# A change to a kernel

A Trainium2 kernel in raw Bass. Each change is traced through the code before it is run; then its result is given, and at the end why.

## The inputs

From the reference program:

~~~python
D_MODEL = 1024
BATCH = 1
SEQ = 256
DEPTH = 1
ATT_HEADS = 8
ATT_KV_HEADS = 2
ATT_HEAD_DIM = 64
ATT_GROUP = ATT_HEADS // ATT_KV_HEADS
WINDOW = 128
BLOCK = 128
ML_HEADS = 4
ML_HEAD_DIM = 128
ML_CHUNK = 64
CONV_WIDTH = 4
MEM_LEN = 256
X_HEADS = 4
X_HEAD_DIM = 128
N_GROUPS = 4
EXPERTS_PER_GROUP = 8
N_EXPERTS = N_GROUPS * EXPERTS_PER_GROUP
TOP_K = 2
D_EXPERT = 512
MOE_BLOCK = 128
EPS = 1e-6
ATT_Q = ATT_HEADS * ATT_HEAD_DIM
ATT_KV = ATT_KV_HEADS * ATT_HEAD_DIM
ML_W = ML_HEADS * ML_HEAD_DIM
MIX_WIDTH = ATT_Q + ML_W
IN_SPLITS = [ATT_Q, ATT_KV, ATT_KV, 2 * ML_W, ML_W, ML_W, 2 * ML_HEADS]
IN_COLS = sum(IN_SPLITS)
IN_OFFSETS = [int(v) for v in np.cumsum(IN_SPLITS)[:-1]]
DEPTH_2 = 2
N_MIXERS = 4
D_FF = 2816
REL_BUCKETS = 32
REL_MAX_DIST = 2048
REL_HEADS = 8
A_HEADS = 8
A_HEAD_DIM = D_MODEL // A_HEADS
IDX_HEADS = 8
IDX_DIM = 64
TOPK_MAX = 256
Q_BLOCK = 128
A_IN = 3 * D_MODEL + IDX_HEADS * IDX_DIM + IDX_DIM + IDX_HEADS
B_CHUNK = 128
B_GROUPS = 8
def setup_inputs(seed=0):
    out = dict(first_inputs(seed))
    for name, value in second_inputs(seed + 1).items():
        if name != "x":
            out[name + "_2"] = value
    return out
def setup_inputs(seed=0):
    import zlib
    import numpy as np
    out = dict(_drawn_inputs(seed))
    spreads = {}
    factors = {'norm_cross': 8.0,
     'norm_mem': 4.162,
     'b_router_group': 16.131,
     'b_router_expert': 4.452,
     'b_b_in_2': 4.06,
     'b_ln_g_2': 3.416,
     'b_ln_b_2': 8.0,
     'norm_ffn': 3.106,
     'b_b_sp_2': 3.334}
    for name, (base, spread) in spreads.items():
        noise = np.random.default_rng([zlib.crc32(name.encode()), seed]).standard_normal(out[name].shape)
        drawn = base * np.exp(spread * noise) if base else spread * noise
        out[name] = __import__('jax').numpy.asarray(drawn.astype(out[name].dtype))
    for name, factor in factors.items():
        out[name] = (out[name] * factor).astype(out[name].dtype)
    return out
~~~

## The kernel

This version passes the check below. Parts that the changes do not touch are left out, as marked.

~~~python
import itertools
import numpy as np
import concourse.bass as bass
from concourse import mybir
from contextlib import ExitStack
F32 = mybir.dt.float32
F32R = mybir.dt.float32r
I32 = mybir.dt.int32
ALU = mybir.AluOpType
ACT = mybir.ActivationFunctionType
AX = mybir.AxisListType
NEG = -1.0e30
# ... lines 13 to 16 left out
PART = 2048
CONST_AT = {"ident": (0, 128), "upper": (128, 512), "eye": (640, 512), "causal": (1152, 512),
# ... lines 19 to 22 left out
LATE_AT, LATE_W = 3876, 456
# ... lines 24 to 26 left out
T = range(2)
# ... lines 28 to 60 left out
    def up(self, name):
        assert name not in self.now, name
        self.n += self.step
        self.now[name] = self.n
        return self.sem, self.step
    def at(self, name):
        assert not self.known or name in self.known, name
        return self.sem, self.known.get(name, self.step)
# ... lines 69 to 72 left out
def weight_parts():
    parts, stage = [], {}
# ... lines 75 to 114 left out
    rows, columns = ((0, 0), (512, 0)), ((0, 0), (0, 512))
# ... lines 116 to 150 left out
def split_plan(order, more_at):
    buffer, left, after, extra = {}, {}, {}, {}
# ... lines 153 to 155 left out
    for j in order:
        if j == more_at and todo:
            extra[j] = todo.pop(0)
            buffer[extra[j]], left[extra[j]] = SPLIT, None
        after[j] = None
        if buffer[j] < SPLIT and todo:
            after[j] = todo.pop(0)
            buffer[after[j]], left[after[j]] = buffer[j], j
    return buffer, left, after, extra
PLACES = {"ua": ((5672, 4096),), "ub": ((38472, 4096),), "uc": ((42568, 4096),), "ud": ((46664, 4096),),
# ... lines 166 to 171 stand in the diff
def expert_places(first, n):
    at, oldest = {}, list(OPEN)
    for x in range(n):
        some = OPEN if x < n - 20 else STEADY if x < n - len(LAST) else LAST
        at[first + x] = next(p for p in oldest if p in some)
        oldest.remove(at[first + x])
        oldest.append(at[first + x])
# ... lines 179 to 185 stand in the diff
    def __init__(self, nc, ctx, a, out, counts):
        self.nc, self.a, self.out = nc, a, out
        self.base = -(-nc.sbuf_base // 32) * 32
        self.signals, self.counts = {}, counts
# ... lines 190 to 192 left out
        self.first, self.memory, self.cross, self.moe, self.f0, self.A, self.f1, self.f2, self.B, self.f3, self.end = [
            Stage(make, n) for n in STAGES]
        self.rest = Stage(make, "rest")
        self.w_hi, self.w_lo, self.w_used = make("w_hi"), make("w_lo"), make("w_used")
        self.d = {n: make("d_" + n, 16) for n in LANDINGS}
        self.parts, self.at = weight_parts()
        first, f0 = self.at["moe"], self.at["f0"]
        place, ring = expert_places(first, f0 - first)
        place.update({i: f"w{i % RING}" for i in range(first)})
        place.update({i: ring[(i - f0) % RING] for i in range(f0, len(self.parts))})
        self.lands = place
        self.before_it, last = {}, {}
        for i in range(len(self.parts)):
            self.before_it[i] = last.get(place[i])
            last[place[i]] = i
# ... lines 208 to 213 stand in the diff
        for x in range(SPLIT):
            self.left[f0 + x] = max(i for i in self.expert if place[i] in SPLITS)
        at = self.place
        self.cst = at("cst", 0, KEPT_W)
        self.gcol = at("gcol", 1832, 128)
        self.rows = at("rows", 1960, 128)
# ... lines 220 to 223 left out
        self.XT = (at("XTh", 15912, 8, 256, dtype=F32R), at("XTl", 17960, 8, 256, dtype=F32R))
        self.wh = at("wh", 20008, SPLIT, PART, dtype=F32R)
        self.wl = at("wl", 26152, SPLIT, PART, dtype=F32R)
        self.PS = ctx.enter_context(nc.psum_tensor("PS", [128, 4096], F32))
# ... lines 228 to 230 left out
        self.ident, self.iota, self.ones = [self.const(n) for n in ("ident", "iota", "ones")]
        late = self.cst[:, CONST_AT["eye"][0]:CONST_AT["eye"][0] + LATE_W]
        self.late, self.places, self.before, self.slot = late, late[:, 0:256], late[:, 256:288], late[:, 288:296]
        self.ranks, self.odd = late[:, 296:424], late[:, 424:456]
        self.upper = self.const("upper").rearrange("p (j s) -> p j s", j=2)
# ... lines 236 to 240 left out
        self.rtab, self.mhalf, self.ss, self.rstd = tiny(8), tiny(8), tiny(2), tiny(2)
# ... lines 242 to 273 left out
        self.warm = here("warm", 20512, 128)
# ... lines 275 to 281 left out
        self.hT_ = here("hTs", 1536, 4, 128)
# ... lines 283 to 292 left out
        self.xgT = (here("xgT0", 4096, 8, 128), here("xgT1", 5120, 8, 128))
# ... lines 294 to 307 left out
        self.units = {n: [at(f"{n}{x}", o, w) for x, (o, w) in enumerate(p)] for n, p in PLACES.items()}
        self.hs = here("hs", 0, 4, 256)
        self.hr = here("hr", 1024, 4, 256)
        self.hT = (here("hTh", 2048, 22, 256, dtype=F32R), here("hTl", 7680, 22, 256, dtype=F32R))
        self.xg_ = here("xg_", 18864, 2, 1024)
        self.gain = self.xtmp.rearrange("p a b -> p (a b)")
# ... lines 314 to 319 left out
        self.w0, self.w1 = here("w0", 11136, 256), here("w1", 11392, 256)
# ... lines 321 to 327 left out
        self.bv, self.gated = here("bv", 12288, 3072), [here(f"gated{x}", 12288 + 1024 * x, 4, 256) for x in T]
        self.wst, self.wsp, self.zb = here("wst", 15360, 8, 128), here("wsp", 16384, 8, 128), here("zb", 17408, 2, 512)
        self.wsum, self.rbb, self.bcol = here("wsum", 16384, 8, 128), here("rbb", 18432, 256), here("bcol", 18688, 72)
        self.bsp, self.shift = here("bsp", 18864, 8, 128), [here(f"shift{x}", 19888 + 512 * x, 4, 128) for x in T]
        self.diagb = here("diagb", 17408, 2, 128)
        self.junke = here("junke", 0, 2, 1024)
    def place(self, name, o, *dims, dtype=F32):
# ... lines 335 to 337 left out
    def here(self, name, o, *dims, dtype=F32):
        return self.place(name, A0 + o, *dims, dtype=dtype)
    def const(self, name):
        o, n = CONST_AT[name]
        return self.cst[:, o:o + n]
    def tiny(self, n):
        o, self.tiny_at = self.tiny_at, self.tiny_at + n
        assert self.tiny_at <= 512
# ... lines 346 to 367 stand in the diff
        return self.a["wt"][self.part_at[i]:self.part_at[i + 1]].rearrange("(p n) -> p n", p=128)
    def pieces(self, i):
        n, b = self.parts[i][0] * self.parts[i][1], self.buffer[i]
        both = (self.wh[:, b, :], self.wl[:, b, :]) if b < SPLIT else self.more_a
        return [x[:, 0:n] for x in both]
    def weights(self, i):
# ... lines 374 to 398 stand in the diff
        return
    if k.left[i] is not None:
        s.wait_ge(*k.w_used.at(k.left[i]))
    s.wait_ge(*k.landing(i).at(i))
    s.activation(k.pieces(i)[0], k.raw(i), ACT.Copy).then_inc(*k.w_hi.up(i))
def split_lo(v, k, i):
    if i is None:
        return
    v.wait_ge(*k.w_hi.at(i))
    h, l = k.pieces(i)
    v.tensor_tensor(l, k.raw(i), h.bitcast(F32), ALU.subtract).then_inc(*k.w_lo.up(i))
HALVES = (slice(0, 1024), slice(1024, 2048))
def split_half_hi(s, k, i, x):
    s.wait_ge(*(k.landing(i).at(i) if x else k.d[f"half{i}"].at(i)))
    s.activation(k.pieces(i)[0][:, HALVES[x]], k.raw(i)[:, HALVES[x]], ACT.Copy).then_inc(
        *k.w_hi.up(i if x else f"half{i}"))
def split_half_lo(v, k, i, x):
    h, l = [y[:, HALVES[x]] for y in k.pieces(i)]
    v.wait_ge(*k.w_hi.at(i if x else f"half{i}"))
    v.tensor_tensor(l, k.raw(i)[:, HALVES[x]], h.bitcast(F32), ALU.subtract).then_inc(
# ... lines 419 to 423 left out
def rows_of(pe, o, xt, kx, t, w, kw, c0, c1, first, final):
    return three(pe, o, [x[:, kx, 128 * t:128 * t + 128] for x in xt], [x[:, kw, c0:c1] for x in w], first, final)
# ... lines 426 to 428 left out
def add_rows(v, k, m, name, t, nn, b, scale=None):
# ... lines 430 to 436 left out
def enter_half(pe, k, m, t, nn, h, xg=None):
# ... lines 438 to 441 left out
        mm = pe.transpose(k.bank(entry_bank(h, t, nn), 128, 128 * j), src[:, t, o:o + 128], k.ident)
    mm.then_inc(*m.pe.up(f"xt{t}.{nn}"))
def enter_tensor(pe, k, m, t, h, xg=None):
    for nn in T:
        enter_half(pe, k, m, t, nn, h, xg)
def enter_gain(v, k, m, t, nn, ready, landed=None, gain=None, xg=None, x=None):
# ... lines 448 to 453 left out
def enter_high(s, k, m, t, h, xt=None, halves=T):
    for nn in halves:
        s.wait_ge(*m.pe.at(f"xt{t}.{nn}"))
        s.activation((k.XT if xt is None else xt)[0][:, 4 * nn:4 * nn + 4, 128 * t:128 * t + 128],
                     k.bank(entry_bank(h, t, nn)).rearrange("p (k i) -> p k i", k=4), ACT.Copy).then_inc(
            *m.s.up(f"xh{t}.{nn}"))
def enter_scalar(s, k, m, t, h, ready, xg=None):
# ... lines 461 to 466 left out
        mm = pe.transpose(k.bank(2 * t + nn, 128, 128 * j), k.X[:, t, o:o + 128], k.ident)
# ... lines 468 to 475 left out
def enter_squares(s, k, m, t, ready, xg=None):
# ... lines 477 to 479 left out
def enter_low(v, k, m, t, h, xt=None, halves=T):
    for nn in halves:
        hi, lo = [x[:, 4 * nn:4 * nn + 4, 128 * t:128 * t + 128] for x in (k.XT if xt is None else xt)]
        v.wait_ge(*m.s.at(f"xh{t}.{nn}"))
        v.tensor_tensor(lo, k.bank(entry_bank(h, t, nn)).rearrange("p (k i) -> p k i", k=4), hi.bitcast(F32),
                        ALU.subtract).then_inc(*m.v.up(f"xl{t}.{nn}"))
# ... lines 486 to 488 left out
def enter_mean(v, k, m, t, ss=None, rstd=None):
    ss, rstd = (k.ss, k.rstd) if ss is None else (ss, rstd)
# ... lines 491 to 493 left out
def enter_gpsimd(g, k, m, rstd=None):
    rstd = k.rstd if rstd is None else rstd
# ... lines 496 to 502 left out
def first_rows(pe, k, m, i, h):
    def rows(t, k0, k1):
        for kk in range(k0, k1):
            mm = rows_of(pe, k.bank(4 - h + t), k.XT, kk, t, k.weights(i + kk // 4), kk % 4, 0, 512, kk == 0, kk == 7)
        return mm
# ... lines 508 to 519 left out
def deep_tail(pe, k, m, i, xt, nk, h, nxt):
    p0 = nk // 2 - 3
    for t in T:
        for p in range(p0, p0 + 3):
# ... lines 524 to 526 left out
            for nn in T:
                for j in range(2):
                    kk = 2 * p + j
# ... lines 530 to 539 left out
        for nn in T:
# ... lines 541 to 572 left out
def rows_part(pe, k, i, xt, p, nparts, jobs):
    pe.wait_ge(*k.w_lo.at(i))
    w = k.weights(i)
    for b, t, c0, c1 in jobs:
        for j in range(4):
            kk = 4 * p + j
# ... lines 579 to 584 left out
def columns_part(pe, k, m, i, p, xt, banks, name, past, some=range(4)):
    pe.wait_ge(*k.w_lo.at(i))
    w = k.weights(i)
    for c in some:
        if p == 0:
            pe.wait_ge(*past[c])
        for j in range(4):
            kk = 4 * p + j
# ... lines 593 to 604 left out
def warm(pe, k, left, right, b, n):
    for _ in range(n):
        pe.matmul(k.bank(b, 128), lhsT=left, rhs=right, start=True, stop=True)
def first_tensor(pe, k):
    m, PS, bank, XT, MT, M = k.first, k.PS, k.bank, k.XT, k.MT, k.memory
# ... lines 610 to 616 left out
        for kk in range(k0, k1):
# ... lines 618 to 641 left out
        mm = pe.matmul(bank(3, 128, 128 * t), lhsT=k.ones, rhs=k.diag[:, t, :], start=True, stop=True)
# ... lines 643 to 657 left out
        mm = pe.transpose(bank(3, 8, 256 + 8 * t), k.gT[0:8, 128 * t:128 * t + 128], k.ident[0:8, 0:8])
# ... lines 659 to 667 left out
    def turn(t, b, n0):
        for n in range(n0, n0 + 8):
            h, j = (n, 0) if t == 0 else (n // 2, n % 2)
            mm = pe.transpose(PS[:, 512 * b + 128 * (n - n0):512 * b + 128 * (n - n0 + 1)],
                              k.L[t][:, h, 128 * j:128 * j + 128], k.ident)
        mm.then_inc(*m.pe.up(f"pt{t}.{n0}"))
# ... lines 674 to 692 left out
        mm = pe.matmul(bank(7, 128, 128 * t), lhsT=k.ones, rhs=k.diagm[:, t, :], start=True, stop=True)
# ... lines 694 to 713 left out
        mm = pe.matmul(PS[0:4, 3584:3840], lhsT=nlf[:, j, :], rhs=k.upper[:, j, :], start=False, stop=j == 1)
    mm.then_inc(*m.pe.up("crow"))
    rows = [(2, 0, 0, 512), (3, 1, 0, 512)]
# ... lines 717 to 722 left out
        mm = pe.matmul(PS[:, 2048 + 256 * h:2304 + 256 * h], lhsT=k.sel[:, 128 * h:128 * h + 128], rhs=k.crow,
                       start=True, stop=True)
# ... lines 725 to 737 left out
        mm = pe.matmul(PS[:, 256 * h:256 * h + 256], lhsT=k.cv[:, h, 128:256], rhs=k.cv[:, 4 + h, :], start=True,
                       stop=True)
# ... lines 740 to 863 left out
        for nn in T:
# ... lines 865 to 877 left out
    for nn in T:
# ... lines 879 to 881 left out
    m, PS, bank, XT, M, c = k.first, k.PS, k.bank, k.XT, k.memory, k.cross
# ... lines 883 to 886 left out
        for nn in T:
# ... lines 888 to 911 left out
        for nn in T:
# ... lines 913 to 1097 left out
    enter_low(v, k, c, 1, CROSS_BANKS, halves=(0,))
    split_lo(v, k, k.after[i + 3])
    enter_low(v, k, c, 1, CROSS_BANKS, halves=(1,))
# ... lines 1101 to 1118 left out
    def low(t):
        h, l = [x[:, 0:4, 128 * t:128 * t + 128] for x in XT]
        v.wait_ge(*c.s.at(f"oh{t}"))
        v.tensor_tensor(l, bank(t).rearrange("p (h s) -> p h s", h=4), h.bitcast(F32), ALU.subtract).then_inc(
            *c.v.up(f"ol{t}"))
# ... lines 1124 to 1149 left out
        for nn in T:
# ... lines 1151 to 1153 left out
def first_scalar(s, k):
    m, PS, bank, a, XT, M, c = k.first, k.PS, k.bank, k.a, k.XT, k.memory, k.cross
# ... lines 1156 to 1285 left out
    def high(t):
        s.wait_ge(*c.pe.at(f"o{t}"))
        s.activation(XT[0][:, 0:4, 128 * t:128 * t + 128], bank(t).rearrange("p (h s) -> p h s", h=4),
                     ACT.Copy).then_inc(*c.s.up(f"oh{t}"))
# ... lines 1290 to 1294 left out
    for nn in T:
# ... lines 1296 to 1333 left out
def first_sync(sp, k):
# ... lines 1335 to 1343 left out
    ones = CONST_AT["iota"][0]
# ... lines 1345 to 1352 left out
def moe_tensor(pe, k):
    m, bank = k.moe, k.bank
# ... lines 1355 to 1371 left out
    for t, nn in ((1, 0), (1, 1), (0, 1), (0, 0)):
# ... lines 1373 to 1377 left out
    pe.wait_ge(*m.s.at("upper"))
    pe.wait_ge(*m.v.at("both"))
    for t, j in ((0, 0), (1, 0), (1, 1)):
        mm = pe.matmul(bank(0, 32, 32 * t), lhsT=k.upper_r[:, j, 128 * t:128 * t + 128], rhs=k.both[:, j, :],
                       start=False, stop=(t, j) == (1, 1))
    mm.then_inc(*m.pe.up("ranks"))
    for j in range(2):
        mm = pe.matmul(bank(1, 32), lhsT=k.upper_r[:, 0, 128:256], rhs=k.both[:, j, :], start=j == 0, stop=j == 1)
# ... lines 1386 to 1404 left out
        mm = pe.matmul(k.bank(2, 16), lhsT=k.Rk[:, q, :], rhs=k.odp[:, q, :], start=q == 0, stop=q == 3)
# ... lines 1406 to 1409 left out
        mm = pe.matmul(k.bank(3, 32), lhsT=k.Rk[:, q, :].bitcast(F32), rhs=k.odg[:, q, :], start=q == 0, stop=q == 3)
# ... lines 1411 to 1415 left out
        mm = pe.matmul(out, lhsT=k.rest_Rk[:, q, :], rhs=od[:, q], start=q == 0, stop=q == 3)
    mm.then_inc(*m.pe.up(p + "slots"))
def experts_tensor(pe, k):
    m, bank = k.moe, k.bank
    def turn_h(j):
        pe.wait_ge(*m.v.at(f"pr{j}"))
# ... lines 1422 to 1449 stand in the diff
            for t in T:
                mm = pe.matmul(bank(4 + 2 * t + nn), lhsT=k.PT[j % 2][:, 128 * t:128 * t + 128],
                               rhs=k.y[x][:, 512 * nn:512 * nn + 512], start=False, stop=(j, x) == (15, 1))
                if (j, x) == (15, 1):
                    mm.then_inc(*m.pe.up(f"c{t}.{nn}"))
        if j < 15 and nn:
            mm.then_inc(*m.pe.up(f"c{j}"))
    for j in PAIRS:
# ... lines 1458 to 1460 left out
        wide_part("gate", j, 0, 0)
# ... lines 1462 to 1465 left out
            seats_tensor(pe, k)
        wide_part("gate", j, 1, 0)
        if j:
            pe.wait_ge(*m.s.at(f"hc{j - 1}"))
# ... lines 1470 to 1475 stand in the diff
                combine(j - 1, nn)
        if j < 15:
            if j == 0:
# ... lines 1479 to 1501 stand in the diff
    rows(0, 0, 2)
    pe.wait_ge(*k.w_lo.at(i))
# ... lines 1504 to 1512 stand in the diff
    pe.wait_ge(*f.v.at("xl1.1"))
    rows(1, 4, 8).then_inc(*k.w_used.up(i + 1))
def moe_vector(v, k):
    m, bank = k.moe, k.bank
    st, wk = k.st, k.wk
    v.wait_ge(*k.d["late"].at("late"))
    for t in T:
        v.wait_ge(*m.g.at(f"rs{t}"))
        v.wait_ge(*m.pe.at(("lg0", "lg")[t]))
# ... lines 1522 to 1526 left out
    el, o1, o2 = wk[:, 1, :, :], wk[:, 2, :, :], wk[:, 3, :, :]
    def first_hit(p, ready, vals, n, hit, best, mark=ALU.is_equal):
        io, before = [x[:, 0:n].unsqueeze(1).broadcast_to([128, 2, n]) for x in (k.iota, k.before)]
        v.wait_ge(*m.v.at(ready))
# ... lines 1531 to 1549 left out
    v.scalar_tensor_tensor(el, o1, NEG, el, ALU.mult, ALU.add).then_inc(*m.v.up("el2"))
    first_hit("sec", "el2", el, 32, o2, e1)
    v.wait_ge(*m.v.at("sec"))
    v.tensor_tensor(k.both, o1, o2, ALU.add).then_inc(*m.v.up("both"))
# ... lines 1554 to 1589 left out
def slots_ranks(v, k, m, ready, ranks, out, p=""):
# ... lines 1591 to 1619 left out
def experts_vector(v, k):
    m, bank = k.moe, k.bank
# ... lines 1622 to 1625 left out
    def low(j, nn):
        o = slice(512 * nn, 512 * nn + 512)
        v.wait_ge(*m.s.at(f"yh{j}.{nn}"))
        v.scalar_tensor_tensor(k.y[1][:, o], bank(2 + nn), k.gseat[:, j:j + 1], k.y[0][:, o].bitcast(F32), ALU.mult,
                               ALU.subtract).then_inc(*m.v.up(f"yl{j}.{nn}"))
# ... lines 1631 to 1636 left out
    for j in PAIRS:
# ... lines 1638 to 1650 left out
        if j == 15:
            v.wait_ge(*k.d["gf"].at("gf"))
            v.wait_ge(*k.d["gain"].at("f0"))
            v.tensor_tensor(k.gain, k.gain, k.gfin, ALU.mult).then_inc(*m.v.up("gain"))
    f, (a, b, c) = k.f0, range(k.at["f0"], k.at["f0"] + SPLIT)
    def entered(t, nn):
        o = slice(512 * nn, 512 * nn + 512)
        v.wait_ge(*m.v.at("gain"))
        v.wait_ge(*m.pe.at(f"c{t}.{nn}"))
        v.tensor_tensor(k.xg_[:, t, o], bank(4 + 2 * t + nn), k.gain[:, o], ALU.mult).then_inc(*f.v.up(f"xg{t}.{nn}"))
    def split_low(x):
        h, l = [y[:, HALVES[x]] for y in k.pieces(a)]
        v.wait_ge(*k.w_hi.at(a if x else "f0"))
        v.tensor_tensor(l, k.raw(a)[:, HALVES[x]], h.bitcast(F32), ALU.subtract).then_inc(*k.w_lo.up(a if x else "f0"))
    low(15, 0)
# ... lines 1666 to 1681 stand in the diff
    v.wait_ge(*m.s.at("gx"))
    v.tensor_reduce(g2, k.gx, AX.X, ALU.add).then_inc(*m.v.up("gs"))
    v.wait_ge(*m.v.at("gs"))
# ... lines 1685 to 1694 left out
    m, PS = k.moe, k.PS
# ... lines 1696 to 1705 left out
def experts_scalar(s, k):
    m, bank = k.moe, k.bank
    s.wait_ge(*m.v.at("gseat"))
    def high(j, nn):
        s.wait_ge(*k.w_used.at(k.at["down", j][nn]))
        if j:
            s.wait_ge(*m.pe.at(f"c{j - 1}"))
        s.activation(k.y[0][:, 512 * nn:512 * nn + 512], bank(2 + nn), ACT.Copy,
                     scale=k.gseat[:, j:j + 1]).then_inc(*m.s.up(f"yh{j}.{nn}"))
    def turned(j):
        s.wait_ge(*m.pe.at(f"ht{j}"))
        if j:
            s.wait_ge(*k.w_used.at(k.at["down", j - 1][1]))
        s.activation(k.hT_.rearrange("p k i -> p (k i)"), bank(1), ACT.Copy).then_inc(*m.s.up(f"hc{j}"))
    for j in PAIRS:
# ... lines 1721 to 1725 left out
        s.activation(k.sg, bank(0), ACT.Silu, scale=k.rseat[:, j:j + 1]).then_inc(*m.s.up(f"si{j}"))
        if j:
            high(j - 1, 0)
            high(j - 1, 1)
        if j < 15:
            seats_first(s, k, j + 1)
    f, (a, b, c) = k.f0, range(k.at["f0"], k.at["f0"] + SPLIT)
# ... lines 1733 to 1756 stand in the diff
def experts_gpsimd(g, k):
    m = k.moe
    g.wait_ge(*k.d["toep"].at("toep"))
    load_gain(g, k, k.f0, k.a["norm_g_2"][0, 0], m.pe.at("xt15.1g"))
    g.wait_ge(*k.w_used.at(max(i for i in k.expert if k.lands[i] == "uc")))
# ... lines 1762 to 1764 left out
def rest_tensor(pe, k):
    m, bank = k.rest, k.bank
    xT = k.yr[:, 1, :]
    pe.wait_ge(*k.moe.s.at("xc0.0g"))
    pe.wait_ge(*k.moe.v.at("xc0.1g"))
    for b, e, n in ROUNDS:
# ... lines 1771 to 1781 left out
        for q in T:
            for x in T:
                pe.wait_ge(*k.d["rest_w"].at((n, q, x)))
                for j in range(4):
                    kk = 4 * x + j
# ... lines 1787 to 1803 left out
        for nn in T:
# ... lines 1805 to 1809 left out
    m, bank = k.rest, k.bank
# ... lines 1811 to 1880 left out
def rest_sync(sp, k):
    m = k.rest
    sp.wait_ge(*k.d["xn"].at("xn"))
    sp.wait_ge(*k.moe.pe.at("xt0.1g"))
    for b, e, n in ROUNDS:
        for q, name in enumerate(("gate", "up", "down")):
            for x, i in enumerate(k.at[name, e // 2]):
                if x:
                    sp.wait_ge(*m.pe.at(f"w{n}.{q}.0"))
                elif q:
                    sp.wait_ge(*m.pe.at(f"w{n}.{q - 1}.1"))
                elif n:
                    sp.wait_ge(*m.pe.at(f"w{n - 1}.2.1"))
                of = k.part_in(i).rearrange("p (k x n) -> p k x n", k=4, x=2)[:, :, e % 2, :]
                sp.dma_start(k.W0.rearrange("p (k n) -> p k n", k=4), of).then_inc(*k.d["rest_w"].up((n, q, x)))
    sp.wait_ge(*k.d["rest_yd"].at(63))
    sp.wait_ge(*m.v.at("xy1.1"))
def moe_settled(eng, k):
    eng.wait_ge(*k.moe.v.at("most"))
def moe_end_scalar(s, k):
    m = k.f0
# ... lines 1902 to 1907 stand in the diff
def moe_end_vector(v, k):
    m = k.f0
    for t in T:
# ... lines 1911 to 1922 left out
    v.tensor_tensor(k.rstd, k.ss2, k.r1, ALU.mult).then_inc(*m.v.up("rs"))
def moe_end_gpsimd(g, k):
    m = k.f0
    g.wait_ge(*m.v.at("ms"))
# ... lines 1927 to 1934 stand in the diff
        for t in T:
# ... lines 1936 to 2004 stand in the diff
def deep_step(pe, k, i, xt, p, nk, h):
    pe.wait_ge(*k.w_lo.at(i))
    w = k.weights(i)
    for t in T:
        for nn in range(2):
            for j in range(2):
                kk = 2 * p + j
                mm = rows_of(pe, k.bank(h + 2 * t + nn), xt, kk, t, w, j, 512 * nn, 512 * nn + 512, kk == 0,
# ... lines 2013 to 2015 left out
A_HEADS = ((slice(0, 8),), (slice(0, 4), slice(4, 8)))
def a_columns(pe, k, i, p, name, past, width=128):
    m = k.A
    pe.wait_ge(*k.w_lo.at(i + p))
    w = k.weights(i + p)
    for c in range(4):
        if p == 0 and past is not None:
            pe.wait_ge(*m.v.at(f"{past}.{c}"))
        for j in range(4):
            kk = 4 * p + j
# ... lines 2026 to 2030 left out
def a_tensor(pe, k, nxt):
    m, PS, XT, bank = k.A, k.PS, k.XT, k.bank
# ... lines 2033 to 2037 left out
        mm = pe.matmul(bank(3, 128, 128 * t), lhsT=k.ones, rhs=k.diag[:, t, :], start=True, stop=True)
    mm.then_inc(*m.pe.up("rb"))
    a_columns(pe, k, i + 2, 1, "qi", None)
    pe.wait_ge(*k.w_lo.at(i + 4))
    for kk in range(8):
        mm = cols_of(pe, k, 2, XT, kk, k.weights(i + 4), kk, 0, 72, kk == 0, kk == 7)
    mm.then_inc(*k.w_used.up(i + 4))
    def index(b, t, n0, n1):
        for n in range(n0, n1):
            h = head_at(n)
            lo = 64 * (h % 2)
            mm = pe.matmul(PS[:, 512 * b + A_W[t] * (n - n0):512 * b + A_W[t] * (n - n0 + 1)],
                           lhsT=k.qi[lo:lo + 64, h // 2, 128 * t:128 * t + 128],
                           rhs=(k.ki2 if lo else k.ki)[lo:lo + 64, 0:A_W[t]], start=True, stop=True)
        mm.then_inc(*m.pe.up(f"ix{t}.{n0}"))
# ... lines 2053 to 2057 left out
        mm = pe.transpose(bank(3, 8, 8 * t), k.ki[64:72, 128 * t:128 * t + 128], k.ident[64:72, 64:72])
# ... lines 2059 to 2088 left out
    def turn(t, b, n0):
        for n in range(n0, n0 + 8):
            h, j = (n, 0) if t == 0 else (n // 2, n % 2)
            mm = pe.transpose(PS[:, 512 * b + 128 * (n - n0):512 * b + 128 * (n - n0 + 1)],
                              k.La[t][:, h, 128 * j:128 * j + 128], k.ident)
        mm.then_inc(*m.pe.up(f"pt{t}.{n0}"))
# ... lines 2095 to 2120 left out
    def out(p, t):
        nn = p // 2
# ... lines 2123 to 2125 left out
        for j in range(4):
            kk = 4 * (p % 2) + j
# ... lines 2128 to 2143 left out
def a_vector(v, k, nxt):
    m, PS, XT, bank = k.A, k.PS, k.XT, k.bank
# ... lines 2146 to 2171 left out
    def index(t, n):
        h = 8 * t + head_at(n)
        if n == 0:
            v.wait_ge(*m.s.at(f"re{t}.0"))
            v.wait_ge(*m.v.at("wi"))
            v.tensor_scalar(k.sc[t], rel[t][:, 0, :], k.wi[:, h:h + 1], None, ALU.mult).then_inc(*m.v.up(f"ix{t}.0"))
            return
        if n == 4 and t:
            v.wait_ge(*m.s.at("re1.4"))
        v.wait_ge(*m.v.at(f"ix{t}.{n - 1}"))
        v.scalar_tensor_tensor(k.sc[t], rel[t][:, n, :], k.wi[:, h:h + 1], k.sc[t], ALU.mult, ALU.add).then_inc(
            *m.v.up(f"ix{t}.{n}"))
# ... lines 2184 to 2235 left out
    def logits(t, x):
        p, hs = f"{t}.{x}", A_HEADS[t][x]
# ... lines 2238 to 2246 left out
    def shares(t, x):
        p, hs = f"{t}.{x}", A_HEADS[t][x]
# ... lines 2249 to 2253 left out
    def low(t):
        h, l = [x[:, :, 128 * t:128 * t + 128] for x in XT]
        v.wait_ge(*m.s.at(f"oh{t}"))
        v.tensor_tensor(l, PS[:, 1024 * t:1024 * t + 1024].rearrange("p (h s) -> p h s", h=8), h.bitcast(F32),
                        ALU.subtract).then_inc(*m.v.up(f"ol{t}"))
# ... lines 2259 to 2275 left out
    for nn in T:
# ... lines 2277 to 2292 left out
    m, PS, XT = k.A, k.PS, k.XT
# ... lines 2294 to 2307 left out
    def high(t):
        s.wait_ge(*m.pe.at(f"o{t}"))
        s.activation(XT[0][:, :, 128 * t:128 * t + 128],
                     PS[:, 1024 * t:1024 * t + 1024].rearrange("p (h s) -> p h s", h=8), ACT.Copy).then_inc(
            *m.s.up(f"oh{t}"))
# ... lines 2313 to 2353 left out
B_BANKS = ((4, 5), (6, 7), (2, 3), (0, 1))
MIXED_AFTER = {1: (0, 1), 2: (2,), 3: (3,), 4: (4, 5)}
def b_tensor(pe, k, nxt):
    m, bank, XT = k.B, k.bank, k.XT
# ... lines 2358 to 2368 left out
        mm = pe.matmul(bank(3, 128, 128 * t), lhsT=k.ones, rhs=k.diagb[:, t, :], start=True, stop=True)
    mm.then_inc(*m.pe.up("rb"))
    for n in range(1, 6):
        jobs = [(B_BANKS[n % 4][t], t, 0, 512) for t in T]
# ... lines 2373 to 2415 left out
def b_vector(v, k, nxt):
# ... lines 2417 to 2477 left out
    def product(n):
        u = k.uT[:, 4 * n:4 * n + 4, :]
        v.wait_ge(*m.s.at(f"u{n}.3"))
        v.wait_ge(*m.v.at(f"g{n}.3"))
        v.tensor_tensor(u, u, k.gated[n % 2], ALU.mult).then_inc(*m.v.up(f"y{n}"))
    def low(n):
        h, l = [x[:, 4 * n:4 * n + 4, :] for x in k.yT]
        v.wait_ge(*m.s.at(f"yh{n}"))
        v.tensor_tensor(l, k.uT[:, 4 * n:4 * n + 4, :], h.bitcast(F32), ALU.subtract).then_inc(*m.v.up(f"yl{n}"))
# ... lines 2487 to 2533 left out
def b_scalar(s, k, nxt):
# ... lines 2535 to 2552 left out
    def high(n):
        s.wait_ge(*m.v.at(f"y{n}"))
        s.activation(k.yT[0][:, 4 * n:4 * n + 4, :], k.uT[:, 4 * n:4 * n + 4, :], ACT.Copy).then_inc(*m.s.up(f"yh{n}"))
# ... lines 2556 to 2587 left out
def tensor_program(pe, k):
    first_tensor(pe, k)
    ahead = pe.mark_branch_hint_location()
# ... lines 2591 to 2605 left out
def vector_program(v, k):
    first_vector(v, k)
    ahead = v.mark_branch_hint_location()
# ... lines 2609 to 2629 left out
    v.scalar_tensor_tensor(k.rstd[:, 1:2], k.ss2[:, 1:2], 1.0 / 1024, k.rstd[:, 1:2], ALU.mult, ALU.add).then_inc(
        *m.v.up("ms1"))
    end_rows(v, k, 1, 0, 512, "out1")
def scalar_program(s, k):
# ... lines 2634 to 2647 left out
    s.wait_ge(*k.f3.v.at("x0.1"))
    s.activation(k.junke[:, 0, :], k.X[:, 0, :], ACT.Square, accum_out=k.ss[:, 0:1]).then_inc(*m.s.up("sq0"))
    for nn, total in enumerate((k.ss, k.ss2)):
        o = slice(512 * nn, 512 * nn + 512)
        s.wait_ge(*k.f3.v.at(f"x1.{nn}"))
# ... lines 2653 to 2656 left out
    s.activation(k.xg_[:, 1, 512:1024], k.xg_[:, 1, 512:1024], ACT.Copy, scale=k.rstd[:, 1:2]).then_inc(
        *m.s.up("out1"))
    s.wait_ge(*m.s.at("out1"))
    s.dma_start(k.out[0, 128:256, 512:1024], k.xg_[:, 1, 512:1024]).then_inc(*k.d["out2"].up(0))
def gpsimd_program(g, k):
# ... lines 2662 to 2675 left out
    b_gpsimd(g, k)
    enter_gpsimd(g, k, k.f3)
    load_gain(g, k, k.end, a["final_g_2"], k.f3.v.at("xg1.1"))
# ... lines 2679 to 2691 stand in the diff
        sp.wait_ge(*k.end.v.at(f"out{t}"))
        sp.dma_start(k.out[0, 128 * t:128 * t + 128, 0:c1], k.xg_[:, t, 0:c1]).then_inc(*k.d["out"].up(t))
    sp.wait_ge(*k.d["out"].at(1))
    sp.wait_ge(*k.d["out2"].at(0))
def build(nc, a, out, counts):
    with ExitStack() as ctx:
        k = Kernel(nc, ctx, a, out, counts)
        with nc.Block() as block:
            @block.tensor
            def _(pe):
                tensor_program(pe, k)
            @block.vector
            def _(v):
                vector_program(v, k)
            @block.scalar
            def _(s):
                scalar_program(s, k)
            @block.gpsimd
            def _(g):
                gpsimd_program(g, k)
            @block.sync
            def _(sp):
# ... lines 2714 to 2734 left out
~~~

## The check

Each version is built for the chip and then run in the instruction-level simulator with its race detector on. The run must end, and the outputs must be finite and agree with the reference within bounds. A version can fail by a data race, a semaphore race, a deadlock, NaN or inf, wrong values, a read of memory that it has not written, or a refusal by the build. The simulator fills memory that was never written with NaN and refuses most reads of bytes that still belong to an earlier tile. The race detector takes semaphore waits and drains, with what follows from them, as order. Queue order serves between TensorE's matmuls and transposes, except in the row-tile case below; on another engine it does not order a compute instruction's write after an earlier compute instruction's read, whatever the distance. It also counts as data races, when nothing orders them, two engines on one PSUM bank and 32-partition quadrant, reads included; two matmuls from different row tiles of one tiling mode into one bank and quadrant; and two Pool instructions in which different Q7 cores both read or both write the same 16 partitions, the cores being counted from each operand's start partition. A wait on an engine's compute instruction covers its earlier compute instructions. Most reads of SBUF or PSUM bytes last written under another tensor's name are refused, padding included.

## Change 1, to the kernel above

~~~diff
--- before.py
+++ after.py
@@ -166,6 +166,8 @@
           "ue": ((9768, 4096),), "uf": ((13864, 2048), (50760, 2048)), "ug": ((20008, 4096),), "uh": ((24104, 4096),),
           "ui": ((28200, 4096),), "uj": ((15912, 4096),)}
 OPEN = tuple(PLACES)
+FILL = (("uf", 0), ("uc", 1), ("ua", 0), ("ua", 1), ("ub", 1), ("ub", 0), ("ue", 0), ("ug", 0), ("uh", 1), ("uc", 0),
+        ("ud", 0), ("ud", 1), ("ue", 1), ("uf", 1), ("ug", 1), ("ui", 0), ("uh", 0), ("ui", 1), ("uj", 0), ("uj", 1))
 SPLITS, LAST = ("ug", "uh", "ui"), ("ub", "ud", "uj")
 STEADY = tuple(n for n in OPEN if n not in SPLITS)
 RINGS = {"w0": "ua", "w1": "ua", "w2": "ue", "w3": "ue", "w4": "uf"}
@@ -179,7 +181,7 @@
     return at, sorted(RINGS, key=lambda p: (oldest.index(RINGS[p]), p))
 STAGES = ("first", "memory", "cross", "moe", "f0", "A", "f1", "f2", "B", "f3", "end")
 LANDINGS = ("ident", "cst", "rows", "x0", "x1", "rel", "ones", "mem", "b", "toep", "sel", "gmix", "gmem", "ga", "gl", "gc", "late", "gf", "gn", "gcn", "wr", "xn", "zero", "bt", "ki",
-            "wsp", "bsp", "bcol", "bv", "gain", "out", "out2", "w0", "half0", "half1", "ua", "ub", "uc", "ud", "ue", "uf", "uf2", "ug", "uh", "ui", "uj", "w1", "w2", "w3", "w4",
+            "wsp", "bsp", "bcol", "bv", "gain", "out", "out2", "w0", "half0", "half1", "end0", "end1", "end2", "halff", "ua", "ub", "uc", "ud", "ue", "uf", "ug", "uh", "ui", "uj", "w1", "w2", "w3", "w4",
             "rest_xg", "rest_w", "rest_yd", "rest_yy")
 A0 = 32296
 class Kernel:
@@ -208,6 +210,7 @@
             if place[i] in PLACES:
                 last.update({p: i for p in RINGS if RINGS[p] == place[i]})
         self.expert = range(first, f0)
+        self.halved = [self.at["up", 15][1], *self.at["down", 15]]
         self.part_at = [0] + list(itertools.accumulate(128 * nk * w for nk, w, _ in self.parts))
         split = [i for i in range(len(self.parts)) if i not in self.expert]
         self.buffer, self.left, self.after, self.extra = split_plan(split, self.at["a_out"])
@@ -346,22 +349,20 @@
         return self.small[:, o:o + n]
     def bank(self, b, n=512, o=0):
         return self.PS[:, b * 512 + o:b * 512 + o + n]
+    def gate_bank(self, m, h, c, t):
+        return 4 + 2 * t + c % 2 if m is self.f0 else 4 - h + 2 * (c % 2) + t
     def col(self, name, k=0, n=1):
         o = GAIN[name] + k
         return self.gcol[:, o:o + n]
     def raw(self, i):
         n, p = self.parts[i][0] * self.parts[i][1], self.lands[i]
         return self.ring[:, int(p[1]), 0:n]
-    def pieces_of(self, i):
+    def unit_half(self, i, h):
         own = self.units[self.lands[i]]
-        if len(own) == 1:
-            return [(own[0], self.part_in(i), self.d[self.lands[i]])]
-        return [(own[x], self.part_in(i)[:, PART * x:PART * x + PART], self.d[self.lands[i] + ("", "2")[x]]) for x in T]
+        return own[h] if len(own) == 2 else own[0][:, PART * h:PART * h + PART]
     def expert_rows(self, i, n, x):
-        own, o = self.units[self.lands[i]], 1024 * n + 512 * x
-        if len(own) == 1:
-            return own[0][:, o:o + 512]
-        return own[n // 2][:, o % PART:o % PART + 512]
+        o = 1024 * (n % 2) + 512 * x
+        return self.unit_half(i, n // 2)[:, o:o + 512]
     def landing(self, i):
         return self.d[self.lands[i]]
     def part_in(self, i):
@@ -374,25 +375,44 @@
         return [x.rearrange("p (k n) -> p k n", n=self.parts[i][1]) for x in self.pieces(i)]
 def wide(x, n, m):
     return x.unsqueeze(2).broadcast_to([128, n, m])
-def opened(k, place):
+def opened(k, place, h):
     m, c, co = k.first, k.cross, k.at["co"]
-    return {"ua": (k.w_lo.at(co - 2), k.w_lo.at(co - 1)), "ub": (m.s.at("hq1"), c.pe.at("xt1.1"), c.s.at("sq1")),
-            "uc": (m.pe.at("ht1"), m.v.at("kc3"), c.pe.at("qt1")), "ud": (c.pe.at("pt1"),),
-            "ue": (k.w_lo.at(co), k.w_lo.at(co + 1)), "uf": (k.w_lo.at(co - 3), c.pe.at("o1")),
-            "ug": (k.w_used.at(co),), "uh": (k.w_used.at(co + 1),), "ui": (k.w_used.at(co + 1),),
-            "uj": (k.moe.pe.at("lg"), k.w_used.at(co + 1))}[place]
+    return {"ua": ((k.w_lo.at(co - 2),), (k.w_lo.at(co - 1),)), "ub": ((m.s.at("hq1"),), (c.pe.at("xt1.1"), c.s.at("sq1"))),
+            "uc": ((c.pe.at("qt1"),), (m.pe.at("ht1"), m.v.at("kc3"))), "ud": ((c.pe.at("sc1.1"),), (c.pe.at("pt1"),)),
+            "ue": ((k.w_lo.at(co),), (k.w_lo.at(co + 1),)), "uf": ((k.w_lo.at(co - 3),), (c.pe.at("o1"),)),
+            "ug": ((k.w_used.at(co - 1),), (k.w_used.at(co),)), "uh": ((k.w_used.at(co + 1),), (k.w_used.at(co - 1),)),
+            "ui": ((k.w_used.at(co),), (k.w_used.at(co + 1),)),
+            "uj": ((k.moe.pe.at("lg"),), (k.w_used.at(co + 1),))}[place][h]
+def load_half(sp, k, i, h, signal):
+    sp.dma_start(k.unit_half(i, h), k.part_in(i)[:, PART * h:PART * h + PART]).then_inc(*signal)
+def fill_places(sp, k, some):
+    for place, h in some:
+        i = k.at["moe"] + OPEN.index(place)
+        for ready in opened(k, place, h):
+            sp.wait_ge(*ready)
+        load_half(sp, k, i, h, k.landing(i).up((i, h)))
 def load_part(sp, k, i):
     if i >= len(k.parts):
         return
     j = k.before_it[i]
     if i in k.expert:
-        for ready in (opened(k, k.lands[i]) if j is None else (k.w_used.at(j),)):
-            sp.wait_ge(*ready)
-        for to, of, landing in k.pieces_of(i):
-            sp.dma_start(to, of).then_inc(*landing.up(i))
+        sp.wait_ge(*k.w_used.at(j))
+        if i in k.halved:
+            load_half(sp, k, i, 0, k.d[f"end{k.halved.index(i)}"].up(i))
+            load_half(sp, k, i, 1, k.landing(i).up((i, 1)))
+        elif len(k.units[k.lands[i]]) == 2:
+            for h in T:
+                load_half(sp, k, i, h, k.landing(i).up((i, h)))
+        else:
+            sp.dma_start(k.units[k.lands[i]][0], k.part_in(i)).then_inc(*k.landing(i).up((i, 1)))
         return
     if j is not None:
         sp.wait_ge(*(k.w_used if j in k.expert else k.w_lo).at(j))
+    if i == k.at["f0"]:
+        for x in T:
+            sp.dma_start(k.raw(i)[:, HALVES[x]], k.part_in(i)[:, HALVES[x]]).then_inc(
+                *(k.landing(i).up(i) if x else k.d["halff"].up(i)))
+        return
     sp.dma_start(k.raw(i), k.part_in(i)).then_inc(*k.landing(i).up(i))
 def split_hi(s, k, i):
     if i is None:
@@ -1422,28 +1442,26 @@
         for x in range(4):
             mm = pe.transpose(bank(1, 128, 128 * x), k.hr_[:, 128 * x:128 * x + 128], k.ident)
         mm.then_inc(*m.pe.up(f"ht{j}"))
-    def landed(i):
-        for _, _, landing in k.pieces_of(i):
-            pe.wait_ge(*landing.at(i))
-    def wide_part(kind, j, p, b):
-        i = k.at[kind, j][p]
-        landed(i)
-        for n in range(4):
-            kk = 4 * p + n
+    def some(i, h, b, left, first, final):
+        for n in (2 * h, 2 * h + 1):
             for x in T:
                 o = slice(64 * x, 64 * x + 64)
-                mm = pe.matmul(k.PS[o, 512 * b:512 * b + 512], lhsT=k.xgT[j % 2][:, kk, o],
-                               rhs=k.expert_rows(i, n, x), start=kk == 0, stop=kk == 7)
-        mm.then_inc(*k.w_used.up(i))
+                mm = pe.matmul(k.PS[o, 512 * b:512 * b + 512], lhsT=left[:, n, o], rhs=k.expert_rows(i, n, x),
+                               start=first and n == 0, stop=final and n == 3)
+        return mm
+    def product(i, b, left, first, final):
+        if i in k.halved:
+            pe.wait_ge(*k.d[f"end{k.halved.index(i)}"].at(i))
+            some(i, 0, b, left, first, final)
+            pe.wait_ge(*k.landing(i).at((i, 1)))
+        else:
+            pe.wait_ge(*k.landing(i).at((i, 1)))
+            some(i, 0, b, left, first, final)
+        some(i, 1, b, left, first, final).then_inc(*k.w_used.up(i))
+    def wide_part(kind, j, p, b):
+        product(k.at[kind, j][p], b, k.xgT[j % 2][:, 4 * p:4 * p + 4], p == 0, p == 1)
     def down(j, nn):
-        i = k.at["down", j][nn]
-        landed(i)
-        for n in range(4):
-            for x in T:
-                o = slice(64 * x, 64 * x + 64)
-                mm = pe.matmul(k.PS[o, 512 * (2 + nn):512 * (3 + nn)], lhsT=k.hT_[:, n, o],
-                               rhs=k.expert_rows(i, n, x), start=n == 0, stop=n == 3)
-        mm.then_inc(*k.w_used.up(i))
+        product(k.at["down", j][nn], 2 + nn, k.hT_, True, True)
     def combine(j, nn):
         for x, ready in ((0, m.s.at(f"yh{j}.{nn}")), (1, m.v.at(f"yl{j}.{nn}"))):
             pe.wait_ge(*ready)
@@ -1470,6 +1488,8 @@
             for nn in T:
                 down(j - 1, nn)
         wide_part("up", j, 0, 1)
+        if j == 15:
+            continue
         if j:
             pe.wait_ge(*m.v.at(f"PT{j - 1}"))
             for nn in T:
@@ -1479,23 +1499,30 @@
                 pe.wait_ge(*m.v.at("gseat"))
             tokens_in(pe, k, j + 1)
         wide_part("up", j, 1, 1)
-    f = k.f0
+    f, i = k.f0, k.at["f0"]
+    def rows(t, k0, k1):
+        for kk in range(k0, k1):
+            mm = rows_of(pe, bank(k.gate_bank(f, 0, 0, t)), k.XT, kk, t, k.weights(i + kk // 4), kk % 4, 0, 512, kk == 0,
+                         kk == 7)
+        return mm
+    wide_part("up", 15, 1, 1)
+    pe.wait_ge(*m.v.at("PT14"))
+    combine(14, 0)
     turn_h(15)
+    combine(14, 1)
     pe.wait_ge(*m.s.at("hc15"))
     pe.wait_ge(*m.v.at("PT15"))
     down(15, 0)
-    warm(pe, k, k.ones, k.upper[:, 0, 0:128], 1, 4)
+    d = k.at["down", 15][1]
+    pe.wait_ge(*k.d["end2"].at(d))
+    some(d, 0, 3, k.hT_, True, True)
     combine(15, 0)
-    down(15, 1)
+    pe.wait_ge(*k.landing(d).at((d, 1)))
+    some(d, 1, 3, k.hT_, True, True).then_inc(*k.w_used.up(d))
     enter_half(pe, k, f, 0, 0, 0)
     enter_half(pe, k, f, 1, 0, 0)
     warm(pe, k, k.ones, k.upper[:, 0, 0:128], 1, 3)
     combine(15, 1)
-    i = k.at["f0"]
-    def rows(t, k0, k1):
-        for kk in range(k0, k1):
-            mm = rows_of(pe, bank(4 + t), k.XT, kk, t, k.weights(i + kk // 4), kk % 4, 0, 512, kk == 0, kk == 7)
-        return mm
     pe.wait_ge(*f.v.at("xl0.0"))
     pe.wait_ge(*m.s.at("x0.0"))
     pe.wait_ge(*k.w_lo.at("f0"))
@@ -1504,9 +1531,10 @@
     rows(0, 2, 4)
     enter_half(pe, k, f, 0, 1, 0)
     pe.wait_ge(*f.v.at("xl1.0"))
-    pe.wait_ge(*m.s.at("x0.1"))
-    rows(1, 0, 4).then_inc(*k.w_used.up(i))
+    pe.wait_ge(*m.s.at("x1.0"))
+    rows(1, 0, 2)
     enter_half(pe, k, f, 1, 1, 0)
+    rows(1, 2, 4).then_inc(*k.w_used.up(i))
     pe.wait_ge(*k.w_lo.at(i + 1))
     pe.wait_ge(*f.v.at("xl0.1"))
     rows(0, 4, 8)
@@ -1666,16 +1694,17 @@
     entered(0, 0)
     entered(1, 0)
     split_low(0)
+    low(15, 1)
+    enter_low(v, k, f, 0, 0, halves=(0,))
     split_low(1)
-    low(15, 1)
-    for t in T:
-        enter_low(v, k, f, t, 0, halves=(0,))
     entered(0, 1)
+    enter_low(v, k, f, 1, 0, halves=(0,))
     entered(1, 1)
     split_lo(v, k, b)
     for t in T:
         enter_low(v, k, f, t, 0, halves=(1,))
     split_lo(v, k, c)
+    split_lo(v, k, k.after[a])
 def gates_vector(v, k):
     m = k.moe
     g1, e1, g2 = k.st[:, 0:2], k.st[:, 2:4], k.st[:, 4:6]
@@ -1733,24 +1762,27 @@
     def residual(t, nn):
         s.wait_ge(*f.v.at(f"xg{t}.{nn}"))
         s.activation(k.X[:, t, 512 * nn:512 * nn + 512], bank(4 + 2 * t + nn), ACT.Copy).then_inc(*m.s.up(f"x{t}.{nn}"))
+    def split_high(x):
+        s.wait_ge(*(k.landing(a) if x else k.d["halff"]).at(a))
+        s.activation(k.pieces(a)[0][:, HALVES[x]], k.raw(a)[:, HALVES[x]], ACT.Copy).then_inc(
+            *k.w_hi.up(a if x else "f0"))
     turned(15)
     high(15, 0)
+    s.wait_ge(*k.w_used.at(k.left[a]))
+    split_high(0)
     residual(0, 0)
+    high(15, 1)
+    enter_high(s, k, f, 0, 0, halves=(0,))
+    split_high(1)
     residual(1, 0)
-    s.wait_ge(*k.w_used.at(k.left[a]))
-    s.wait_ge(*k.landing(a).at(a))
-    for x in T:
-        s.activation(k.pieces(a)[0][:, HALVES[x]], k.raw(a)[:, HALVES[x]], ACT.Copy).then_inc(
-            *k.w_hi.up(a if x else "f0"))
-    high(15, 1)
-    for t in T:
-        enter_high(s, k, f, t, 0, halves=(0,))
+    enter_high(s, k, f, 1, 0, halves=(0,))
     split_hi(s, k, b)
     residual(0, 1)
+    enter_high(s, k, f, 0, 0, halves=(1,))
+    split_hi(s, k, c)
+    enter_high(s, k, f, 1, 0, halves=(1,))
     residual(1, 1)
-    for t in T:
-        enter_high(s, k, f, t, 0, halves=(1,))
-    split_hi(s, k, c)
+    split_hi(s, k, k.after[a])
 def moe_gpsimd(g, k):
     m = k.moe
     enter_gpsimd(g, k, m)
@@ -1902,6 +1934,7 @@
     for t in T:
         s.wait_ge(*k.moe.s.at(f"x{t}.1"))
         s.activation(k.xg_[:, t, :], k.X[:, t, :], ACT.Square, accum_out=k.ss[:, t:t + 1]).then_inc(*m.s.up(f"sq{t}"))
+    split_hi(s, k, k.after[k.at["f0"] + 1])
     for t in T:
         s.wait_ge(*m.v.at(f"xf{t}"))
         s.activation(k.xg_[:, t, :], k.X[:, t, :], ACT.Square, accum_out=k.ss2[:, t:t + 1]).then_inc(*m.s.up(f"sf{t}"))
@@ -1927,8 +1960,11 @@
     g.tensor_tensor(k.r1, k.r1, k.mhalf[:, 0:2], ALU.pow).then_inc(*m.g.up("r1"))
     g.wait_ge(*m.v.at("mf"))
     g.tensor_tensor(k.ss2, k.ss2, k.mhalf[:, 0:2], ALU.pow).then_inc(*m.g.up("r2"))
+def turn_banks(k, m, h, c):
+    if c < 10:
+        return [h + 2 * (c % 2) + t for t in T]
+    return [k.gate_bank(m, h, 9, t) for t in T]
 def ffn_tensor(pe, k, m, i, h, nxt):
-    g = 4 - h
     if m is not k.f0:
         first_rows(pe, k, m, i, h)
     def turn(c, b):
@@ -1936,69 +1972,77 @@
             slot = 2 * (c % 2) + t
             pe.wait_ge(*m.v.at(f"pr{c}.{t}"))
             for j in range(2):
-                mm = pe.transpose(k.bank(b + t, 128, 128 * j), k.hr[:, slot, 128 * j:128 * j + 128], k.ident)
+                mm = pe.transpose(k.bank(b[t], 128, 128 * j), k.hr[:, slot, 128 * j:128 * j + 128], k.ident)
             mm.then_inc(*m.pe.up(f"ht{c}.{t}"))
     for c in range(1, 11):
-        jobs = [(g + 2 * (c % 2) + t, t, 0, 512) for t in T]
+        jobs = [(k.gate_bank(m, h, c, t), t, 0, 512) for t in T]
         if c >= 2:
             pe.wait_ge(*m.v.at(f"pr{c - 2}.1"))
+        elif m is k.f0:
+            pe.wait_ge(*k.moe.s.at("x0.1"))
+            pe.wait_ge(*k.moe.s.at("x1.1"))
         rows_part(pe, k, i + 2 * c, k.XT, 0, 2, jobs)
-        turn(c - 1, h + 2 * ((c - 1) % 2))
+        late = m is k.f0 and c == 1
+        if not late:
+            turn(c - 1, turn_banks(k, m, h, c - 1))
         rows_part(pe, k, i + 2 * c + 1, k.XT, 1, 2, jobs)
+        if late:
+            turn(c - 1, turn_banks(k, m, h, c - 1))
     pe.wait_ge(*m.v.at("tl9.1"))
     i += 22
     deep_step(pe, k, i, k.hT, 0, 22, h)
-    turn(10, g + 2)
+    turn(10, turn_banks(k, m, h, 10))
     for p in range(1, 8):
         deep_step(pe, k, i + p, k.hT, p, 22, h)
     pe.wait_ge(*m.v.at("tl10.1"))
     deep_tail(pe, k, m, i, k.hT, 22, h, nxt)
 def ffn_vector(v, k, m, i, h, nxt):
-    g = 4 - h
     def turn(c, b):
         for t in T:
             hi, lo = [x[:, 2 * c:2 * c + 2, 128 * t:128 * t + 128] for x in k.hT]
             v.wait_ge(*m.s.at(f"th{c}.{t}"))
-            v.tensor_tensor(lo, k.bank(b + t, 256).rearrange("p (k i) -> p k i", k=2), hi.bitcast(F32),
+            v.tensor_tensor(lo, k.bank(b[t], 256).rearrange("p (k i) -> p k i", k=2), hi.bitcast(F32),
                             ALU.subtract).then_inc(*m.v.up(f"tl{c}.{t}"))
     for c in range(11):
         if c:
-            turn(c - 1, h + 2 * ((c - 1) % 2))
-        split_lo(v, k, k.after[i + 2 * c])
+            turn(c - 1, turn_banks(k, m, h, c - 1))
+        if c or m is not k.f0:
+            split_lo(v, k, k.after[i + 2 * c])
         for t in T:
             slot = 2 * (c % 2) + t
             v.wait_ge(*m.s.at(f"si{c}.{t}"))
-            v.scalar_tensor_tensor(k.hr[:, slot, :], k.bank(g + 2 * (c % 2) + t, 256, 256), k.rstd[:, t:t + 1],
+            v.scalar_tensor_tensor(k.hr[:, slot, :], k.bank(k.gate_bank(m, h, c, t), 256, 256), k.rstd[:, t:t + 1],
                                    k.hs[:, slot, :], ALU.mult, ALU.mult).then_inc(*m.v.up(f"pr{c}.{t}"))
         split_lo(v, k, k.after[i + 2 * c + 1])
     i += 22
-    turn(10, g + 2)
+    turn(10, turn_banks(k, m, h, 10))
     for p in range(8):
         split_lo(v, k, k.after[i + p])
     tail_vector(v, k, m, i + 10, h, nxt, 0.5)
 def ffn_scalar(s, k, m, i, h, nxt, factor):
-    g = 4 - h
     def turn(c, b):
         for t in T:
             s.wait_ge(*m.pe.at(f"ht{c}.{t}"))
             s.activation(k.hT[0][:, 2 * c:2 * c + 2, 128 * t:128 * t + 128],
-                         k.bank(b + t, 256).rearrange("p (k i) -> p k i", k=2), ACT.Copy).then_inc(
+                         k.bank(b[t], 256).rearrange("p (k i) -> p k i", k=2), ACT.Copy).then_inc(
                 *m.s.up(f"th{c}.{t}"))
     for c in range(11):
         if c:
-            turn(c - 1, h + 2 * ((c - 1) % 2))
-        split_hi(s, k, k.after[i + 2 * c])
+            turn(c - 1, turn_banks(k, m, h, c - 1))
+        if c or m is not k.f0:
+            split_hi(s, k, k.after[i + 2 * c])
         if c == 0:
             s.wait_ge(*factor)
         s.wait_ge(*k.w_used.at(i + 2 * c + 1))
         for t in T:
             if c >= 2:
                 s.wait_ge(*m.v.at(f"pr{c - 2}.{t}"))
-            s.activation(k.hs[:, 2 * (c % 2) + t, :], k.bank(g + 2 * (c % 2) + t, 256), ACT.Silu,
+            s.activation(k.hs[:, 2 * (c % 2) + t, :], k.bank(k.gate_bank(m, h, c, t), 256), ACT.Silu,
                          scale=k.rstd[:, t:t + 1]).then_inc(*m.s.up(f"si{c}.{t}"))
-        split_hi(s, k, k.after[i + 2 * c + 1])
+        if c or m is not k.f0:
+            split_hi(s, k, k.after[i + 2 * c + 1])
     i += 22
-    turn(10, g + 2)
+    turn(10, turn_banks(k, m, h, 10))
     for p in range(8):
         split_hi(s, k, k.after[i + p])
     tail_scalar(s, k, m, i + 10, h, nxt)
@@ -2679,13 +2723,12 @@
     enter_gpsimd(g, k, k.end)
 def sync_program(sp, k):
     first_sync(sp, k)
-    ahead = k.at["moe"] + OPEN.index("uj")
-    for i in range(k.at["moe"], ahead):
-        load_part(sp, k, i)
+    fill_places(sp, k, FILL[:-1])
     moe_settled(sp, k)
     with sp.If(sp.value_load(k.most[0:1, :]) > SEATS):
         rest_sync(sp, k)
-    for i in range(ahead, len(k.parts)):
+    fill_places(sp, k, FILL[-1:])
+    for i in range(k.at["moe"] + len(OPEN), len(k.parts)):
         load_part(sp, k, i)
     for t in T:
         c1 = (1024, 512)[t]
~~~

### Trace

1. The hunks in order.
 - `FILL` is added: twenty (place, half) entries for the ten opening units. `("uc", 1)` comes before `("uc", 0)`, `("ub", 1)` before `("ub", 0)`, and `("uh", 1)` before `("uh", 0)`.
 - `LANDINGS`: `uf2` goes; `end0`, `end1`, `end2` and `halff` come.
 - `halved` lists the second up part and both down parts of pair 15. `gate_bank` is added: f0 gets banks 4+2t+c%2.
 - `unit_half` replaces `pieces_of`, and `expert_rows` uses it.
 - `opened` now gives waits per half. `load_half` and `fill_places` load units in halves, and `load_part` does so for the parts in `halved` and for `uf`; f0's first part is also loaded in halves, on `halff` and its own landing.
 - `experts_tensor`: `some` and `product` replace the two loops. The last pair is reordered: combine(14, 0), turn_h(15), combine(14, 1), and down(15, 1) is split around combine(15, 0).
 - `rows` for f0 uses banks 4 and 6. The waits become `x1.0`, and `w_used` for f0 moves to rows(1, 2, 4).
 - Vector and scalar tails are interleaved differently, and `after[a]` is split early.
 - The ffn functions take lists of turn banks, and f0 waits for `x0.1` and `x1.1` at c=1.
 - `sync_program` calls `fill_places` with `FILL[:-1]`, then the rest, then the ordinary loads.

2. Addresses of halves. For a 4096-wide unit, h=0 gives columns 0..2047 and h=1 gives 2048..4095. In `expert_rows`, n=0,1 go to half 0 and n=2,3 to half 1, with offsets 0, 512, 1024, 1536. For n=3, x=1: half 1, offset 1536, ending at 2048. `uf` has two own pieces of 2048 and returns `own[h]`. The DRAM side takes the same columns. No index leaves its unit.

3. Coverage of `FILL`. Each of ua, ub, uc, ud, ue, uf, ug, uh, ui, uj occurs once with 0 and once with 1. `expert_places` takes the first ten parts through OPEN in order, so part first+1 is `ub`, first+2 is `uc` and first+7 is `uh`. All bytes get a writer. `FILL[-1:]` is `("uj", 1)`, issued after the If. The ordinary loop starts at moe+10, and there `before_it` is set.

4. Which value does each first landing have? The issue line is `load_half(sp, k, i, h, k.landing(i).up((i, h)))`, and `up` does `self.n += self.step` with step 16, in emission order. For `ua`: (i,0)=16, (i,1)=32. For `ub`, emitted 1 then 0: (i,1)=16, (i,0)=32. For `uc` and `uh` likewise (i,1)=16, (i,0)=32. The other seven have (i,1)=32.

5. Which value does TensorE wait for? Outside `halved`, `product` has `pe.wait_ge(*k.landing(i).at((i, 1)))`, then `some(i, 0, ...)`, then `some(i, 1, ...)`. First trip, gate 0 part 0 in `ua`: wait 32, both halves landed. Second trip, part first+1 in `ub`: the wait is for 16. Does something else cover the other half? `product` has no wait on (i, 0), and the value is looked up by name, not by the unit's total. Nothing printed closes it.

6. Can the 16 come from either transfer? The sync queue issues `ub` half 1, then waits on `hq1`, then issues `ub` half 0. No line waits for the first transfer's landing before the second is issued. The Trainium skill's DMA page says completion is not FIFO per issuing engine, that each transfer counts up to 16 through separate engines, and that two DMAs in flight on one semaphore can fill each other's count. So `ub` >= 16 can be met by half 0's increments, half 1's, or a mix. After it, `some(i, 0, ...)` reads columns 0..2047, written by the DMA whose full count is 32. `uc` is worse spaced: its half 0 is issued eight entries after half 1. `uh` has the same form. The wait is ambiguous, and the reads behind it are unordered with one write.

7. Does the sharing hurt elsewhere? For ua, ud, ue, ug, ui and uj the wait is 32, the sum of both, so no mix short of both meets it. A later `uf` load issues (i,0), (i,1) and waits for the second total; its issue follows `w_used` of the previous occupant, whose wait took the full total. These close.

8. Halved parts. `up[15][1]` has `end0`, `down[15][0]` has `end1`, and `down[15][1]` has `end2`, matching `pe.wait_ge(*k.d["end2"].at(d))`. The second half takes the landing under (i, 1), and each of the three places had its earlier count consumed before `w_used`. These waits have separate semaphores and close. In down(15, 1), start is set at n=0 and stop at n=3 on bank 3; combine(15, 0) in between writes banks 4 and 6, another bank pair, so the accumulation survives.

9. f0 banks. rows(0) uses bank 4 after `x0.0`, and rows(1) uses bank 6 after `x1.0`, the residual reads of those banks. Chunk 1 uses banks 5 and 7, and waits for `x0.1` and `x1.1` before it. Turn 10 uses gate_bank with c=9, banks 5 and 7, the odd pair. Closed for the printed lines.

10. Deadlock in the tail? Scalar: high(15, 0), split_high(0), residual(0, 0), high(15, 1). `xg0.0` needs c0.0, from combine(15, 0), which needs `yh15.0` and `yl15.0`; both precede. high(15, 1) needs down(15, 1), which does not need it. `after[a]` needs `w_used(a)`, from rows(1, 2, 4), behind enter_half(1, 1), which needs `xg1.1`; vector's entered(1, 1) comes before its wait for the later splits. No cycle appears. Several waits in `opened` rest on left-out lines and stay unjudged.

11. Weighing. The `ub` wait for 16 is met on the second expert part on every schedule, with two unordered DMAs behind it. The wait comes ahead of the matmul that reads the uncovered half, so the forecast is a semaphore race first, with a data race on the same unit as the close alternative.

Verdict before the run: it fails with a semaphore race (chance of passing: 5 in 100).

### Result

The version failed with a semaphore race.

~~~text
SemaphoreRace: PE (I-4511) waits for semaphore $191 s_d_ub >= 16, which can be met by SP (I-17346) (incremented it to 16) and also by SP (I-17348) (incremented it to 32): on hardware the wait may pass after either.
~~~

## Trying a fix

Steps 5 and 6 found it: PE waits on `s_d_ub` for 16, the `(i, 1)` count of SP's first transfer, while SP's second raises it to 32. The last-issued half must own `(i, 1)`. Naming by issue order in `fill_places` mends `ub`, `uc` and `uh`, keeping `FILL`.

~~~diff
--- before.py
+++ after.py
@@ -391,5 +391,6 @@
         for ready in opened(k, place, h):
             sp.wait_ge(*ready)
-        load_half(sp, k, i, h, k.landing(i).up((i, h)))
+        final = h == [x for p, x in FILL if p == place][-1]
+        load_half(sp, k, i, h, k.landing(i).up((i, int(final))))
 def load_part(sp, k, i):
     if i >= len(k.parts):
~~~

Every opening unit now gives 16 to `(i, 0)` and 32 to `(i, 1)`, so `product` waits for both transfers before either half is read. The names stay unique, including `uj` across the two calls. TensorE may wait longer on `ub`, `uc` and `uh`, but neither of their transfers waits for expert work. The main risk is a data race hidden until now, since several per-half waits in `opened` rest on left-out lines. Chance of passing: 77 in 100.

The patched version passed the check.

The pass confirms that the total of 32 orders both halves of the opening units before `product` reads them, and the check found no other fault behind the message; the patched version was not run on a chip. The patch cures the fault and keeps `FILL` and its per-half waits. It gives up only the match between a landing's name and its half: for `ub`, `uc` and `uh`, `(i, 1)` now names half 0.

## Why change 1 failed

The rule is the message's, and the Trainium skill's DMA page agrees: two DMAs in flight on one semaphore can fill each other's count. A wait for the lower count is safe only if the other transfer's increments are ordered after the wait, or after the increments that the wait counted. Here SP issues the second transfer behind neither, so the wait must take the total of both. Before the change a one-piece unit had a single transfer, and `uf` a second landing, `uf2`. A chip would be harmed: at the lower count a half, or part of each, can still be in flight, so stale bytes can enter the product.

The trace in hindsight. The forecast was right, and steps 4 to 6 decided it. The result settles the doubt for `ub`; `uc` and `uh` rest on the same arithmetic, and no run showed them failing. Not fully shown: step 7's "A later `uf` load issues (i,0), (i,1)" holds for parts outside `halved`. `expert_places` puts the last three expert parts in `LAST`, which has no `uf`, so the sentence holds in full if the halved parts are those three; the order of the parts is in lines left out. Step 8 does not name the three places either. Steps 9 and 10 rest partly on left-out lines. The data race named beside it is the same fault, and the patched version has neither.

To carry over. When one transfer is split into two on one semaphore and the issue order varies by buffer, compute the value that the consumer's named wait gets for each buffer. Check that it is the total of both, or, where nothing behind the wait reads the later transfer's half, that the later transfer's increments are ordered after the wait or after the earlier transfer's full count.
